# A change to a kernel

A Trainium2 kernel in raw Bass. Each change is traced through the code before it is run; then its result is given, and at the end why.

## The inputs

From the reference program:

~~~python
D_MODEL = 1024
BATCH = 1
SEQ = 256
DEPTH = 2
CHUNK = 64
N_MEM = 256
NORM_EPS = 1e-6
NEG_BIG = -1e30
GATE_CLIP = 60.0
MIX_WIDTH = D_MODEL
POOL_WIDTH = MIX_WIDTH // 2
POOL_WINDOWS = (2, 4, 8, 16)
POOL_GROUPS = len(POOL_WINDOWS)
POOL_GROUP_DIM = POOL_WIDTH // POOL_GROUPS
REC_WIDTH = MIX_WIDTH - POOL_WIDTH
REC_EXPAND = 128
REC_HEADS = REC_WIDTH // REC_EXPAND
REC_HEAD_DIM = REC_WIDTH // REC_HEADS
ATT_HEADS = 16
ATT_HEAD_DIM = MIX_WIDTH // ATT_HEADS
BAND_CHUNKS = 8
BAND = (BAND_CHUNKS + 1) * CHUNK
REL_CLIP = 256
MEM_HEADS = 4
MEM_HEAD_DIM = D_MODEL // MEM_HEADS
FF_DIM = 4 * D_MODEL
N_EVEN = (DEPTH + 1) // 2
N_ODD = DEPTH // 2
N_A_LAYERS = DEPTH // 2
N_B_LAYERS = DEPTH - N_A_LAYERS
HEAD_DIM = 64
SB_HEADS = D_MODEL // HEAD_DIM
SWA_Q_HEADS = D_MODEL // HEAD_DIM
SWA_KV_HEADS = 4
SWA_GROUP = SWA_Q_HEADS // SWA_KV_HEADS
WINDOW = 128
Q_BLOCK = 128
D_FF = 2816
ROPE_THETA = 10000.0
RMS_EPS = 1e-6
FFN_RES_SCALE = 0.5
def setup_inputs(seed=0):
    out = dict(first_inputs(seed))
    for name, value in second_inputs(seed + 1).items():
        if name != "x":
            out[name + "_2"] = value
    return out
def setup_inputs(seed=0):
    import zlib
    import numpy as np
    out = dict(_drawn_inputs(seed))
    spreads = {}
    factors = {'rec_out_gain': 2.774,
     'rel_bias': 4.163,
     'ffn1_norm_2': 8.0,
     'mix_norm_2': 8.0,
     'ffn2_norm_2': 8.0,
     'kv_norm_2': 8.0,
     'swa_sinks_2': 200.0,
     'final_norm_2': 23.749}
    for name, (base, spread) in spreads.items():
        noise = np.random.default_rng([zlib.crc32(name.encode()), seed]).standard_normal(out[name].shape)
        drawn = base * np.exp(spread * noise) if base else spread * noise
        out[name] = __import__('jax').numpy.asarray(drawn.astype(out[name].dtype))
    for name, factor in factors.items():
        out[name] = (out[name] * factor).astype(out[name].dtype)
    return out
~~~

## The kernel

This version passes the check below. Parts that the changes do not touch are left out, as marked.

~~~python
from contextlib import ExitStack
import numpy as np
import concourse.bass as bass
from concourse import mybir
P = 128
S = 256
TB = S // P
D = 1024
KT = D // P
CH = 256
RAW = 3
RING = 3
# ... lines 13 to 15 left out
LOWEST = -3e38
REL = 256
# ... lines 18 to 33 left out
        self.norm, self.rms, self.xn, self.turned, self.x, self.y = norm, rms, xn, turned, x, y
        self.chunk, self.copied, self.added = chunk, copied, added
        self.hid, self.hid_hi, self.up, self.head, self.ctx, self.rot, self.front, self.summed = hid, hid_hi, up, head, ctx, rot, front, summed
def constants():
# ... lines 38 to 43 left out
    for m in LEVELS:
        half = (i // m) % 2
# ... lines 46 to 50 left out
        same = (i[:, None] // (2 * m)) == (i[None, :] // (2 * m))
        pair.append(same & (half[:, None] == 0) & (half[None, :] == 1))
    t["span"] = np.concatenate(span, 1)
    t["pair"] = np.concatenate(pair, 1)
    tok = np.arange(S)
    pool = []
    for w in POOL_WINDOWS:
        for b in range(TB):
            tau = b * P + i[:, None]
            inside = (tau <= tok[None, :]) & (tau > tok[None, :] - w)
            count = np.minimum(tok + 1, w).astype(np.float32)[None, :]
            pool.append(inside / count - (tau == tok[None, :]))
    t["pool"] = np.concatenate(pool, 1)
    q = tok.reshape(TB, P)
    swa = []
    for b in range(TB):
# ... lines 67 to 69 left out
        swa.append(np.where((qq - kk >= 0) & (qq - kk < 128), 0.0, NEG)[:, seen])
    t["swa"] = np.concatenate(swa, 1)
    t["strict"] = (i[:, None] < i[None, :])
    half = 32
# ... lines 74 to 84 stand in the diff
    t["suffix"] = -1.0 * (i[:, None] >= i[None, :])
    t["minus"] = -np.ones((P, P))
    return {k: np.ascontiguousarray(v, dtype=np.float32) for k, v in t.items()}
def build(nc, a, out):
# ... lines 89 to 98 left out
    def sem(name):
        return ctx.enter_context(nc.semaphore(name))
    with ctx:
# ... lines 102 to 105 left out
        xn = sb("xn", [P, TB, D])
# ... lines 107 to 118 left out
        arena = sb("arena", [P, 15872])
        Y = ctx.enter_context(nc.psum_tensor("Y", [P, 4, 512], f32))
# ... lines 121 to 127 left out
        def tiles(ap, n):
            return ap.rearrange("p (a b) -> p a b", a=n)
# ... lines 130 to 155 left out
        qT, kT = (tiles(room(8 * S), 8) for _ in range(2))
# ... lines 157 to 172 left out
        turn_c = room(P)
        rot = [room(2 * S) for _ in range(2)]
# ... lines 175 to 192 left out
        cols_copied = sem("cols_copied")
        up_halved = sem("up_halved")
        half_done, half_copied, cols_added = sem("half_done"), sem("half_copied"), sem("cols_added")
# ... lines 196 to 226 left out
        stick_in, swa_in = sem("stick_in"), sem("swa_in")
# ... lines 228 to 250 left out
        probs_used = sem("probs_used")
        sink_ready = sem("sink_ready")
# ... lines 253 to 258 stand in the diff
        folded = sem("folded")
        fold_exp = sem("fold_exp")
# ... lines 261 to 268 left out
        def col(name, l, c, off=0):
            first = c * CH + off
            return weight(name, l).rearrange("(k p) n -> p k n", p=P)[:, :, bass.ds(first, CH)]
        def wide_col(name, l, c):
            part, first = c % 2 * 512, c // 2 * 512
            return weight(name, l)[part:part + 512, first:first + 512].rearrange("(k p) n -> p k n", p=P)
# ... lines 275 to 294 left out
        def halves(t, c):
            return t[:, 2 * c:2 * c + 2, :]
# ... lines 297 to 308 left out
        net = [("norm", "at"), ("even_cols", even_cols, even_to), ("even",), ("rows", "w_out_ab", 0),
# ... lines 310 to 329 left out
        def counts(s):
# ... lines 331 to 334 left out
            if s[0] == "meanwhile":
                keys = sum(spec[3] == "T" for spec in s[1])
# ... lines 337 to 356 left out
        before, so_far = [], dict(norm=0, rms=0, xn=0, turned=0, x=0, y=0, chunk=0, copied=0, hid=0,
# ... lines 358 to 367 left out
        for s, at in before:
# ... lines 369 to 376 left out
        def lagging(i):
            return net[i] == ("norm", "ahead") and net[i - 1] == ("post",)
        def roots_of(at):
            return 1 + [before[i][1] for i in range(len(net)) if lagging(i)].index(at)
# ... lines 381 to 398 left out
            return Y[:, i % 2, :]
        def value_banks(kind):
# ... lines 401 to 406 stand in the diff
            return C[:, i % 2 * 2:i % 2 * 2 + 2, :]
        def turn_bank(k):
# ... lines 409 to 423 left out
        def _(sp):
            def load(src, slot, at, first=False):
                if not first:
# ... lines 427 to 486 left out
        def _(pool):
# ... lines 488 to 499 left out
            for s, at in before:
                if s[0] == "even_cols":
                    pool.wait_ge(half_hi, HALVED)
                if s[0] in ("norm", "post", "even_cols", "meanwhile", "kv_cols") and s != ("norm", "same") and at.norm > 0:
# ... lines 504 to 518 left out
                elif s[0] == "kv_cols":
                    pool.wait_ge(x_ready, at.x)
                    for to, src in ((rope[:, 0, :], a["cos"]), (rope[:, 1, :], a["sin"]), (turn_c, a["turn"]),
# ... lines 522 to 527 stand in the diff
                        for odd in range(2):
                            pool.dma_start(kdup[64 * row:64 * row + 64, odd:4:2, :], kT[64 * odd:64 * odd + 64, 0:2, :]).then_inc(kdup_in, 16)
                    pool.wait_ge(sink_ready, 1)
# ... lines 531 to 536 left out
                    def times_cos(c):
                        if c < 2:
                            pool.wait_ge(cols_added, at.added + c + 1)
                        else:
                            pool.wait_ge(cols_copied, at.copied + c - 1)
                        pool.wait_ge(rotated, at.rot + c)
                        cos = rope[:, 0:1, :].broadcast_to([P, 2, S])
                        nc.gpsimd.tensor_tensor(tiles(rot[0], 2), halves(qT, c), cos, ALU.mult).then_inc(by_cos, 1)
# ... lines 545 to 554 left out
                elif s[0] == "att" and s[1] == "band":
# ... lines 556 to 559 left out
                    def load_bias(p):
# ... lines 561 to 563 left out
                        first = 2 * p * (2 * REL + 1) + REL - S + 1
                        for q, keys in ((0, S), (64, 192)):
                            src = bass.AP(table.tensor, first + q, [[1, 64], [2 * REL + 1, 2], [1, keys]])
                            pool.dma_start(to[q:q + 64, :, 0:keys], src).then_inc(bias_in[p % 2], 16)
# ... lines 568 to 573 left out
                elif s[0] == "att":
# ... lines 575 to 578 left out
                    nc.gpsimd.tensor_scalar(unseen_b[:], mask[:, 0:P], -1.0, -NEG, ALU.add, ALU.mult).then_inc(unseen_ready, 1)
                    nc.gpsimd.tensor_copy(ident_b[:], ident[:]).then_inc(unseen_ready, 1)
        @block.scalar
        def _(act):
            seq = [0]
            def again(ins):
                seq[0] += 1
                ins.then_inc(act_seq, 1)
                act.wait_ge(act_seq, seq[0])
# ... lines 588 to 656 left out
            def norm_hi(to, at, banks, blocks=range(TB)):
                for b in blocks:
                    for h in range(2):
                        act.wait_ge(xt_ready, at.turned + 2 * b + h + 1)
# ... lines 661 to 732 left out
            def copied(i, specs, to, at):
                if specs[i][3] == "W":
                    if to[i] is not None:
                        first = (i - 1) % 4
# ... lines 737 to 745 left out
                nc.scalar.activation(to[i], tiles(src, 2), f).then_inc(cols_copied, 1)
            def part_copied(i, kind, at):
                if i == 0:
                    return
                if i == 1:
                    act.wait_ge(chunk_done, at.chunk + 2)
                    for b in range(TB):
                        nc.scalar.activation(vt[:, b, 0:512], value_banks(kind)[b], ACT.Copy).then_inc(cols_copied, 1)
                elif PARTS[i][0] == "v":
                    act.wait_ge(chunk_done, at.chunk + i + 1)
                    nc.scalar.activation(qkv_to[i], tiles(part_bank(i), 2), ACT.Copy).then_inc(cols_copied, 1)
# ... lines 757 to 777 left out
            def kv_cols_(to, at):
                for i in range(2):
# ... lines 780 to 783 left out
                    if i == 0:
                        nc.scalar.activation(to[0], tiles(Y[:, 0, :], 2), ACT.Copy).then_inc(cols_copied, 1)
# ... lines 786 to 793 left out
            def relu_ff(at, roots):
                n = at.chunk
                def units(j, t=None):
                    step = (lambda v: v) if t is None else (lambda v: t * 3 + v)
                    if roots is None:
                        act.wait_ge(up_summed, step(at.summed + j))
                        nc.scalar.activation(relu[j % 3], total[j % 3], ACT.Relu).then_inc(cols_copied, 1)
                    act.wait_ge(cols_copied, step(at.copied + j + 1))
                    nc.scalar.activation(full[j % 3], relu[j % 3], ACT.Square)
                    nc.scalar.activation(hid_h[:, j % 3, :], relu[j % 3], ACT.Square).then_inc(hid_hi, 1)
                def last_unit(k):
                    j, part = N_REL - 1, slice(k * S, (k + 1) * S)
                    if roots is None:
                        act.wait_ge(up_summed, at.summed + j + k)
                        nc.scalar.activation(relu[j % 3][:, part], total[j % 3][:, part], ACT.Relu).then_inc(cols_copied, 1)
                    act.wait_ge(cols_copied, at.copied + j + k + 1)
# ... lines 810 to 813 left out
                if roots is None:
                    nc.scalar.activation(relu[0], front_bank, ACT.Relu).then_inc(cols_copied, 1)
                else:
                    act.wait_ge(roots_ready, roots_of(roots))
# ... lines 818 to 820 left out
                    last.then_inc(cols_copied, 1)
                act.wait_ge(cols_copied, at.copied + 1)
# ... lines 823 to 826 left out
                else:
                    for b in range(TB):
                        nc.scalar.activation(diagonal[:, b * P:(b + 1) * P], ident[:], ACT.Copy,
                                             scale=root(b, roots)).then_inc(roots_spread, 1)
                    front_out(at).then_inc(hid_hi, 1)
                    act.wait_ge(roots_spread, 3 * roots_of(roots))
# ... lines 833 to 849 left out
            def swiglu(at, roots):
                n = at.chunk
                def gate(j, t=None):
                    step = (lambda k, v: v) if t is None else (lambda k, v: t * k + v)
                    act.wait_ge(gate_summed, step(2, at.up + j))
                    nc.scalar.activation(relu[j % 2], total[0], ACT.Silu).then_inc(cols_copied, 1)
                hi(n + AHEAD)
                act.wait_ge(chunk_done, n + 1)
                if roots is None:
                    nc.scalar.activation(relu[0], Y[:, 0, :], ACT.Silu).then_inc(cols_copied, 1)
                else:
                    act.wait_ge(roots_ready, roots_of(roots))
                    for b in range(TB):
                        part = slice(b * S, (b + 1) * S)
                        last = nc.scalar.activation(relu[0][:, part], Y[:, 0, part], ACT.Silu, scale=root(b, roots))
                    last.then_inc(cols_copied, 1)
                    for b in range(TB):
                        nc.scalar.activation(diagonal[:, b * P:(b + 1) * P], ident[:], ACT.Copy,
                                             scale=root(b, roots)).then_inc(roots_spread, 1)
                hi(n + 1 + AHEAD)
                def three(j, t=None):
                    b = n + 2 + 3 * j + AHEAD
                    hi(b, t)
                    if j == 0 and roots is not None:
                        act.wait_ge(roots_spread, 3 * roots_of(roots))
                        nc.scalar.activation(spread, Y[:, 3, 0:S], ACT.Copy).then_inc(spread_copied, 1)
                    gate(j + 1, t)
                    if j == 0:
                        front_out(at).then_inc(front_hi, 1)
                    hi(b + 1, t)
                    hi(b + 2, t)
                three(0)
                with nc.scalar.Fori(0, GLU_TURNS) as t:
                    for j in range(1, 3):
                        three(j, t)
                for j in range(1 + 2 * GLU_TURNS, N_GLU - 1):
                    three(j)
# ... lines 887 to 933 left out
            def exps(kind, p, at):
# ... lines 935 to 940 left out
                for h in (2 * p, 2 * p + 1):
                    act.wait_ge(scores_scaled, h0 + h + 1)
                    for b, (first, end) in enumerate(SEEN_BLOCKS if kind == "band" else ((0, P + 1), (P + 1, SINKED))):
                        j = 2 * h + b
                        last = nc.scalar.activation(probs[p % 3][:, h % 2, first:end], seen[h % 4][:, first:end], ACT.Exp, scale=-1.0,
                                                    bias=a_stat[:, 0, j:j + 1], accum_out=a_stat[:, 1, j:j + 1])
                    last.then_inc(probs_ready, 1)
            def swa(to, at):
                n = at.chunk
                def query(c):
                    act.wait_ge(chunk_done, n + c + 1)
                    if c < 2:
# ... lines 953 to 958 stand in the diff
                hi(n + 3)
                exps("swa", 0, at)
# ... lines 961 to 1126 left out
        def _(dve):
            V = nc.vector
            seq = [0]
            def again(ins):
                seq[0] += 1
                ins.then_inc(dve_seq, 1)
                dve.wait_ge(dve_seq, seq[0])
# ... lines 1134 to 1196 left out
            def norm_lo(to, at, banks, blocks=range(TB), some=range(2)):
                h, l = (mem_h, mem_l) if to == "mem" else (at_h, at_l)
                for b in blocks:
                    for k in some:
                        dve.wait_ge(at_hi, at.turned + 2 * b + k + 1)
# ... lines 1202 to 1223 left out
            def post_add(b):
                V.tensor_tensor(x[:, b, :], x[:, b, :], xn[:, b, :], ALU.add).then_inc(x_ready, 1)
# ... lines 1226 to 1243 left out
            def y_added(at):
# ... lines 1245 to 1252 left out
                V.scalar_tensor_tensor(x[:, 1, :], xn[:, 1, :], r, x[:, 1, :], ALU.mult, ALU.add).then_inc(x_ready, 1)
# ... lines 1254 to 1296 left out
            def add_last(factor, at, then):
# ... lines 1298 to 1302 left out
                V.scalar_tensor_tensor(x[:, 1, low], Y[:, 2, :], factor, x[:, 1, low], ALU.mult, ALU.add).then_inc(x_half, 1)
# ... lines 1304 to 1306 left out
                V.scalar_tensor_tensor(x[:, 1, high], Y[:, 3, :], factor, x[:, 1, high], ALU.mult, ALU.add).then_inc(x_ready, 1)
# ... lines 1308 to 1315 left out
                V.scalar_tensor_tensor(r, part, 3.0, guess, ALU.add, ALU.mult).then_inc(last_r, 1)
# ... lines 1317 to 1332 left out
            def add(factor, at, blocks=range(TB)):
                for b in blocks:
# ... lines 1335 to 1338 left out
                    V.scalar_tensor_tensor(x[:, b, :], Y[:, 2 * b:2 * b + 2, :].rearrange(flat), factor, x[:, b, :],
                                           ALU.mult, ALU.add).then_inc(x_ready, 1)
# ... lines 1341 to 1343 left out
            def added(i, to, at):
                dve.wait_ge(half_copied, at.added + i + 1)
                V.tensor_tensor(to[i], two_banks(i)[:, :, S:2 * S], to[i], ALU.add).then_inc(cols_added, 1)
            def part_added(i, k, kind, at):
                dve.wait_ge(half_copied, at.added + 2 * (i - 2) + k + 1)
                to, parts, size = qkv_half(i, k, kind)
                V.scalar_tensor_tensor(to, parts[1], size, to, ALU.mult, ALU.add).then_inc(cols_added, 1)
# ... lines 1351 to 1353 left out
            def relu_ff(at, roots):
                n = at.chunk
                by_token = spread[:, None, :].broadcast_to([P, 2, S])
                def units(j, t=None):
# ... lines 1358 to 1360 left out
                    else:
                        V.reduce_sum(tiles(total[j % 3], 2), halves_of(j % 2), X).then_inc(up_summed, 1)
                        dve.wait_ge(up_summed, (at.summed + j) if t is None else t * 3 + (at.summed + j))
                        if j == 1:
                            dve.wait_ge(spread_copied, roots_of(roots))
                        V.scalar_tensor_tensor(tiles(relu[j % 3], 2), tiles(total[j % 3], 2), 0.0, by_token,
                                               ALU.max, ALU.mult).then_inc(cols_copied, 1)
# ... lines 1368 to 1370 left out
                def last_sum(k):
# ... lines 1372 to 1378 left out
                    if roots is not None:
                        dve.wait_ge(up_summed, at.summed + j + k)
                        V.scalar_tensor_tensor(relu[j % 3][:, k * S:(k + 1) * S], part, 0.0, spread,
                                               ALU.max, ALU.mult).then_inc(cols_copied, 1)
# ... lines 1383 to 1402 left out
                with nc.vector.Fori(0, REL_TURNS, 2) as t:
                    for j in range(1, 7):
                        two(j, t)
                for j in range(1 + 3 * REL_TURNS, N_REL - 1):
                    two(j)
            def swiglu(at, roots):
                n = at.chunk
                def units(j, t=None):
                    step = (lambda k, v: v) if t is None else (lambda k, v: t * k + v)
                    dve.wait_ge(chunk_done, step(6, n + 3 * j + 1))
                    V.reduce_sum(tiles(total[1], 2), halves_of(1), X).then_inc(up_summed, 1)
                    dve.wait_ge(cols_copied, step(2, at.copied + j + 1))
                    dve.wait_ge(up_summed, step(2, at.summed + j))
                    up = total[1]
                    if roots is not None:
# ... lines 1418 to 1427 left out
                dve.wait_ge(cols_copied, at.copied + 1)
                if roots is None:
                    V.tensor_tensor(full[0], Y[:, 1, :], relu[0], ALU.mult).then_inc(front_ready, 1)
                else:
                    for b in range(TB):
                        part, j = slice(b * S, (b + 1) * S), 2 * roots.rms + b
# ... lines 1434 to 1436 left out
                def gate(j, t=None):
                    step = (lambda k, v: v) if t is None else (lambda k, v: t * k + v)
                    dve.wait_ge(chunk_done, step(6, n + 3 * j))
                    if j >= 2:
                        dve.wait_ge(cols_copied, step(2, at.copied + j))
                    if roots is None:
# ... lines 1443 to 1446 left out
                    if j == 1 and t is None:
                        dve.wait_ge(spread_copied, roots_of(roots))
                    V.tensor_tensor(tiles(total[0], 2), tiles(total[0], 2), by_token, ALU.mult).then_inc(gate_summed, 1)
                def spread_silu(j, t=None):
                    step = (lambda k, v: v) if t is None else (lambda k, v: t * k + v)
                    dve.wait_ge(cols_copied, step(2, at.copied + j + 1))
                    V.tensor_tensor(tiles(relu[j % 2], 2), tiles(relu[j % 2], 2), by_token, ALU.mult).then_inc(silu_spread, 1)
                def three(j, t=None):
# ... lines 1455 to 1459 left out
                    if roots is not None:
                        spread_silu(j + 1, t)
                    lo(b + 1, t)
                    units(j + 1, t)
                    lo(b + 2, t)
                three(0)
                with nc.vector.Fori(0, GLU_TURNS) as t:
                    for j in range(1, 3):
                        three(j, t)
                for j in range(1 + 2 * GLU_TURNS, N_GLU - 1):
                    three(j)
# ... lines 1471 to 1516 left out
            def maxima(kind, p, at, bank):
# ... lines 1518 to 1521 left out
                for h in (2 * p, 2 * p + 1):
# ... lines 1523 to 1525 left out
                    for b, (first, end) in enumerate(SEEN_BLOCKS):
                        if kind == "band":
                            added, size, least = bias[p % 2][:, h % 2 * S + (1 - b) * P:h % 2 * S + S], -1.0, -LOWEST
                            to = seen[h % 4][:, first:end]
                        else:
                            added, size, least = mask[:, first:end], -0.125, sinks[:, 16 + h:17 + h]
# ... lines 1532 to 1546 left out
            def swa(at):
                n, bank = at.chunk, lambda h: C[:, h % 2, :]
                def query_added(c):
                    dve.wait_ge(half_copied, at.added + c + 1)
                    V.tensor_tensor(q_to[c], key_banks(c)[:, :, S:2 * S], q_to[c], ALU.add).then_inc(cols_added, 1)
# ... lines 1552 to 1603 left out
            def keeps(p):
                for h in (2 * p, 2 * p + 1):
                    dve.wait_ge(soft_ready, h + 1)
                    V.scalar_tensor_tensor(pair_pr[p % 3][:, h % 2, :], stick_bank(h)[:, 0:SEEN], 0.0, band_sc[h % 4],
                                           ALU.max, ALU.add).then_inc(keep_ready, 1)
# ... lines 1609 to 1615 left out
            def att(kind, at):
                if kind == "band":
                    dve.wait_ge(bias_masked, 2)
                for j in range(15):
# ... lines 1620 to 1640 left out
                        part_added(j, 0, kind, at)
                    if j == 11 and kind == "band":
# ... lines 1643 to 1660 stand in the diff
            def rope_keys(at):
                dve.wait_ge(swa_in, 16 * 5)
                V.tensor_scalar(sinks[:, 16:32], sinks[:, 0:16], -1.0, None, ALU.mult).then_inc(sink_ready, 1)
                rope_(kT, 0, at.rot - 1, 2)
            def kv_cols_(at):
                norm_scale("same", at)
# ... lines 1667 to 1670 left out
            def even_cols_(n, at):
                f = f_t.rearrange(flat)
                by_block = lambda t: t[:, None, :].broadcast_to([P, TB, 512])
                for i in range(n):
# ... lines 1675 to 1683 left out
                    elif i == 3:
                        dve.wait_ge(cols_copied, at.copied + 4)
# ... lines 1686 to 1704 left out
                    elif i == 8:
                        dve.wait_ge(gates_ln, 1)
                        dve.wait_ge(keys_shared, 1)
                        V.tensor_tensor(f, soft_f, xn[:, 0, :], ALU.add).then_inc(decays_ready, 1)
# ... lines 1709 to 1714 left out
            def even(at):
# ... lines 1716 to 1719 left out
                for l in range(2 + len(LEVELS)):
# ... lines 1721 to 1735 left out
                    if l >= 1:
                        dve.wait_ge(level_score, l + 1)
                        bank = 2 * (l % 2)
                        if l == 1:
                            V.tensor_copy(score[2], tiles(C[:, bank, :], 4)).then_inc(level_used, 1)
                        else:
                            pairs = pair_c[:, (l - 2) * P:(l - 1) * P].bitcast(i32)[:, None, :].broadcast_to([P, 4, P])
                            dve.wait_ge(level_used, l)
                            for b in range(TB):
                                last = V.copy_predicated(score[b], pairs, tiles(C[:, bank + b, :], 4))
# ... lines 1746 to 1752 left out
                again(V.tensor_scalar(h_stat[:, 3, :], h_stat[:, 0, :], 1.0 / P, EPS, ALU.mult, ALU.add))
                newton(h_stat[:, 2, :], h_stat[:, 3, :], [h_stat[:, k, :] for k in range(4, 7)])
                for b in range(TB):
                    r = h_stat[:, 6, 4 * b:4 * b + 4][:, :, None].broadcast_to([P, 4, P])
                    again(V.tensor_tensor(tiles(xn[:, b, 0:512], 4), tiles(C[:, 2 + b, :], 4), r, ALU.mult))
# ... lines 1758 to 1763 left out
                        lo(at.chunk + 1 + AHEAD)
            V.memset(zeros[:], 0.0).then_inc(zeros_set, 1)
            V.memset(first_rows[0:P - 1, :], 0.0).then_inc(first_rows_cleared, 1)
            for i, (s, at) in enumerate(before):
                if s == ("norm", "same"):
                    rope_keys(at)
                elif s == ("norm", "ahead"):
                    (last, last_at) = before[i - 1]
                    if lagging(i):
                        post_lagging(last_at, at, Y if net[i + 1][0] == "relu_ff" else C, net[i - 2][0] == "rows")
                    else:
                        add_ahead(last[1], last_at, at, net[i + 1][0] == "swa")
                elif s[0] in ("post", "add") and net[i + 1][0] == "norm":
                    continue
                elif s == ("norm", "out"):
                    add_last(before[i - 1][0][1], before[i - 1][1], at)
# ... lines 1780 to 1783 left out
                elif s[0] == "add":
                    add(s[1], at)
# ... lines 1786 to 1793 left out
                elif s[0] == "rows":
                    cols(2 if s[1] == "w_out_ab" else 0, 2 if net[i + 1][0] == "post" else 3, at)
                elif s[0] == "relu_ff":
                    relu_ff(at, before[i - 1][1] if lagging(i - 1) else None)
                elif s[0] == "swiglu":
                    swiglu(at, before[i - 1][1] if lagging(i - 1) else None)
                elif s[0] == "swa":
                    swa(at)
                elif s[0] == "att":
                    att(s[1], at)
                elif s[0] == "even":
                    even(at)
        @block.tensor
        def _(pe):
            mm = nc.tensor.matmul
            def split_ready(n, t=None):
                pe.wait_ge(lo_split, n + 1 if t is None else t * 6 + (n + 1))
            def front_part(n, h, l, b, to, split, passes=(0, 2, 1), end=None):
# ... lines 1812 to 1814 left out
                for j in passes:
# ... lines 1816 to 1819 left out
                    for k in range(KT):
# ... lines 1821 to 1823 left out
                        last = mm(to[:, b * S:(b + 1) * S], still[:, k, part], moving[:, k, :],
# ... lines 1825 to 1886 left out
            def two_chunk(n, hl, banks, turned=None, some=range(2)):
                split_ready(n)
                if turned is not None:
                    pe.wait_ge(at_lo, turned)
# ... lines 1891 to 1951 left out
            def col_halves(n, bank, at=None):
                wh, wl = (w[:, n, :].rearrange("p (k c) -> p k c", k=KT) for w in (w_hi, w_lo))
                for i in range(2):
                    part = slice(i * P, (i + 1) * P)
                    for step, (half, j) in enumerate(((0, 0), (1, 0), (0, 2), (0, 1), (1, 2), (1, 1))):
# ... lines 1957 to 1960 left out
                        if at is not None:
                            pe.wait_ge(at_lo if j == 2 else at_hi, at.turned - 4 + 2 * i + half + 1)
# ... lines 1963 to 1981 left out
            def cols(specs, at, some=None):
                for i in range(len(specs)) if some is None else some:
                    kind, src = specs[i][3:]
                    h, l = (mem_h, mem_l) if src == "mem" else (at_h, at_l)
                    if kind == "W":
                        if i >= 4 and i % 2 == 0:
                            keys = sum(spec[3] == "T" for spec in specs)
                            if keys > 0 and specs is not even_cols:
                                pe.wait_ge(cols_added, at.added + min(i - 1, keys))
                            else:
                                pe.wait_ge(cols_copied, at.copied + i - 2)
                        wide_chunk(at.chunk + i, h, l, C[:, i // 2 * 2 % 4:i // 2 * 2 % 4 + 2, :], i % 2)
                        continue
                    if specs is not even_cols:
                        if i >= 2:
                            pe.wait_ge(cols_added, at.added + i - 1)
# ... lines 1998 to 2000 left out
                    if i >= 4:
                        pe.wait_ge(cols_copied, at.copied + i - 3)
# ... lines 2003 to 2006 left out
            def meanwhile(specs, at):
                n = len(specs) if len(specs) == 2 else len(specs) - 1
                pe.wait_ge(cols_copied, at.copied)
                pe.wait_ge(cols_added, at.added)
# ... lines 2011 to 2057 left out
            def spread_roots(at):
                pe.wait_ge(roots_spread, 3 * roots_of(at) - 1)
                mm(Y[:, 3, 0:S], all_ones, diagonal, start=True, stop=True).then_inc(roots_spread, 1)
            def relu_ff(at, same, lag):
# ... lines 2062 to 2072 left out
                if same:
                    pe.wait_ge(cols_added, at.added)
# ... lines 2075 to 2108 left out
            def last_rows(n, h, l):
                wh, wl = (w[:, n % RING, :].rearrange("p (k c) -> p k c", k=2) for w in (w_hi, w_lo))
                for half, done in ((0, half_summed), (1, chunk_done)):
                    for k in range(2):
                        for still, moving, j in ((h[k], wh, 0), (h[k], wl, 1), (l[k], wh, 2)):
                            last = mm(Y[:, 2 + half, :], still[:, P:2 * P], moving[:, k, half * 512:(half + 1) * 512],
                                      start=False, stop=k == 1 and j == 2)
                    last.then_inc(done, 1)
            def swiglu(at, same, final, lag):
                n = at.chunk
                h, l = (mem_h, mem_l) if same else (at_h, at_l)
                hl = mem_hl if same else at_hl
# ... lines 2121 to 2130 left out
                    row_chunk(n + 3 * N_GLU - 1 if end else n + 3 * j + 4, *hidden(j % 2), t is None and j == 0, end, t, blocks, parts)
                split = at.turned - 4
                if same:
# ... lines 2134 to 2140 stand in the diff
                if lag is not None:
                    front_part(n, h, l, 1, Y[:, 0, :], split, (0, 1), 2)
                    front_part(n + 1, h, l, 0, Y[:, 1, :], split, (1,))
# ... lines 2144 to 2148 left out
                    front_part(n + 1, h, l, 1, Y[:, 1, :], split).then_inc(chunk_done, 1)
                pair_chunk(n + 2, hl, 0)
                if lag is not None:
# ... lines 2152 to 2159 stand in the diff
                with nc.tensor.Fori(0, GLU_TURNS) as t:
                    for j in range(1, 3):
# ... lines 2162 to 2177 left out
            def mem_att(specs, at):
                h0 = at.head
                def mem_scores(i):
                    pe.wait_ge(cols_added, at.added + i + 1)
# ... lines 2182 to 2188 left out
                def mem_turn(k):
                    pe.wait_ge(probs_scaled, h0 + k + 1)
                    pe.wait_ge(cols_added, at.added + 3)
# ... lines 2192 to 2196 left out
                def mem_context(k):
                    pe.wait_ge(probs_copied, h0 + k + 1)
                    for half in range(2):
                        for kb in range(2):
                            first = k * S + half * P
# ... lines 2202 to 2205 left out
                pe.wait_ge(cols_copied, at.copied)
# ... lines 2207 to 2222 left out
            def scores(kind, p, at, bank):
                for b, (first, end) in enumerate(SEEN_BLOCKS):
                    for h in (2 * p, 2 * p + 1):
                        keys = half_of(kT, h) if kind == "band" else kdup[64 * (h % 2):64 * (h % 2) + 64, h // 4, :]
# ... lines 2227 to 2230 left out
            def turns(p, at, probs=swa_pr):
                for h in (2 * p, 2 * p + 1):
# ... lines 2233 to 2235 left out
                    for k in range(3):
                        first = k * P + (k > 0 and probs is swa_pr)
                        last = nc.tensor.transpose(C[:, 2 + h % 2, k * P:(k + 1) * P],
                                                   probs[p % 3][:, h % 2, first:first + P], ident[:])
                    last.then_inc(probs_turned, 1)
            def context(p, to, value, used):
                for kb in range(2):
                    for h in (2 * p, 2 * p + 1):
                        last = mm(to[64 * (h % 2):64 * (h % 2) + 64, kb * P:S], vt[:, kb, value(h) * 64:value(h) * 64 + 64],
# ... lines 2245 to 2247 left out
            def swa(at):
                n = at.chunk
                split = at.turned - 4
                def query(c, half):
                    if half == 0:
# ... lines 2253 to 2263 stand in the diff
                        pe.wait_ge(kdup_in, 64)
                    if p >= 1:
# ... lines 2266 to 2272 left out
                        pe.wait_ge(ctx_lo, at.ctx + p - 1)
                    context(p, att_bank(p), lambda h: h // 4, probs_used)
# ... lines 2275 to 2281 stand in the diff
                    row_chunk(n + 4 + r, [att_pair(0, 2 * r + k) for k in range(2)], [att_pair(1, 2 * r + k) for k in range(2)],
                              r == 0, r == 3, blocks=[b])
# ... lines 2284 to 2291 left out
                turn(0)
# ... lines 2293 to 2295 left out
                turn(1)
                pair_scores(1)
                query(2, 1)
                pair_scores(2)
# ... lines 2300 to 2313 stand in the diff
                part_rows(0, 0)
                pair_scores(6)
# ... lines 2316 to 2344 left out
            def suffixes(p):
                if p == 0:
                    pe.wait_ge(sums_rounded, 1)
                for h in (2 * p, 2 * p + 1):
                    to = stick_bank(h)
                    for part, done, end in ((keep_h[p % 2][:, h % 2, :], keep_hi, False),
                                            (keep_l[p % 2][:, h % 2, :], keep_lo, True)):
                        pe.wait_ge(done, h + 1)
# ... lines 2353 to 2356 left out
            def att(kind, specs, at):
# ... lines 2358 to 2362 left out
                for j in range(14):
                    if j < 2:
                        if j == 0:
                            if kind == "band":
                                pe.wait_ge(cols_added, a0 - 1)
                            wide_front(n, at, value_banks(kind), kind == "stick")
                    elif j < 10:
                        for i in range(2):
                            if j >= 3:
                                pe.wait_ge(cols_added, a0 + 2 * (j - 3) + i + 1)
                            elif i == 1:
                                pe.wait_ge(cols_copied, c0 + 2)
                            two_chunk(n + j, at_hl, [Y[:, k, :] for k in range(2)], some=[i])                                 .then_inc(half_done if i == 0 else chunk_done, 1)
                    elif j < 12:
                        pe.wait_ge(cols_added, a0 + 15 + j % 2)
                        col_chunk(n + j, specs[j][3], at_h, at_l, part_bank(j))
                    else:
                        if j == 12:
                            pe.wait_ge(cols_copied, c0 + 4)
                            pe.wait_ge(ctx_lo, at.ctx + 5)
                        att_rows(j - 12)
                    for p in CONTEXTS_BEHIND.get(j, ()):
                        pe.wait_ge(cols_copied, c0 + p // 2 + 1)
# ... lines 2386 to 2391 left out
                    if j in SCORES_BEHIND:
                        p = SCORES_BEHIND[j]
                        pe.wait_ge(cols_added, a0 + p // 2 * 4 + 4)
# ... lines 2395 to 2403 left out
                        else:
                            turns(TURNS_BEHIND[j], at, pair_pr)
# ... lines 2406 to 2417 stand in the diff
                pe.wait_ge(x_ready, at.x)
                two_block(n + 1, at_hl, key_banks(1), 0, split, [0])
# ... lines 2420 to 2426 left out
            def even_cols_(specs, at):
                for i in range(len(specs)):
                    cols(specs, at, [i])
                    if i == 3:
                        pe.wait_ge(cols_copied, at.copied + 1)
                        norm(at, Y)
                    elif i == 6:
                        pe.wait_ge(at_lo, at.turned + 4)
                        pe.wait_ge(pool_in, 32)
                        pe.wait_ge(cols_copied, at.copied + 6)
# ... lines 2437 to 2454 left out
            def even(at):
# ... lines 2456 to 2480 left out
                pe.wait_ge(cols_copied, at.copied)
# ... lines 2482 to 2489 left out
                for l in range(1, 2 + len(LEVELS)):
# ... lines 2491 to 2502 left out
                    bank = 2 * (l % 2)
                    for b in range(1 if l == 1 else TB):
                        for h in range(4):
                            keys = qk[:, h, 0:P] if l == 1 else qk[:, h, b * P:(b + 1) * P]
# ... lines 2507 to 2588 left out
~~~

## The check

Each version is built for the chip and then run in the instruction-level simulator with its race detector on. The run must end, and the outputs must be finite and agree with the reference within bounds. A version can fail by a data race, a semaphore race, a deadlock, NaN or inf, wrong values, a read of memory that it has not written, or a refusal by the build. The simulator fills memory that was never written with NaN and refuses most reads of bytes that still belong to an earlier tile.

## Change 1, to the kernel above

~~~diff
--- before.py
+++ after.py
@@ -74,11 +74,11 @@
     freq = np.float32(10000.0) ** (-np.arange(half, dtype=np.float32) / np.float32(half))
     ang = tok.astype(np.float32)[None, :] * freq[:, None].astype(np.float32)
     t["cos"] = np.tile(np.cos(ang), (4, 1))
-    t["sin"] = np.tile(np.sin(ang), (4, 1))
+    t["sin"] = np.tile(np.concatenate([-np.sin(ang), np.sin(ang)], 0), (2, 1))
     turn = np.zeros((P, P))
     for d in range(P):
         if d % 64 < half:
-            turn[d + half, d] = -1.0
+            turn[d + half, d] = 1.0
         else:
             turn[d - half, d] = 1.0
     t["turn"] = turn
@@ -253,6 +253,7 @@
         ctx_hi, ctx_lo = sem("ctx_hi"), sem("ctx_lo")
         turned, rotated = sem("turned"), sem("rotated")
         by_cos = sem("by_cos")
+        keys_swapped, queries_swapped = sem("keys_swapped"), sem("queries_swapped")
         kdup_in, sinks_put = sem("kdup_in"), sem("sinks_put")
         unseen_ready = sem("unseen_ready")
         z_ready = sem("z_ready")
@@ -401,6 +402,11 @@
             return [Y[:, 1, :], C[:, 0, :]] if kind == "stick" else [C[:, b, :] for b in range(TB)]
         def key_banks(i):
             return Y[:, 2 * i:2 * i + 2, :]
+        def other_half(t, c, q):
+            first = 32 * (q + 1 - 2 * (q % 2))
+            return halves(t, c)[first:first + 32, :, :].rearrange("p a b -> p (a b)")
+        def swapped(c):
+            return xn[:, 0, (c - 2) * 512:(c - 1) * 512]
         def first_halves(at):
             return 8 if at.added == att_added[1] else 0
         def two_banks(i):
@@ -522,6 +528,9 @@
                                     (mask, a["swa"]),
                                     (sinks[:, 0:16], a["swa_sinks_2"][0].partition_broadcast(P))):
                         pool.dma_start(to, src).then_inc(swa_in, 16)
+                    pool.wait_ge(cols_added, at.added + 1)
+                    for q in range(4):
+                        pool.dma_start(rot[1][32 * q:32 * q + 32, :], other_half(kT, 0, q)).then_inc(keys_swapped, 16)
                 elif s[0] == "swa":
                     pool.wait_ge(rotated, at.rot)
                     for row in range(2):
@@ -953,6 +962,9 @@
                         nc.scalar.activation(to[c], key_banks(c)[:, :, 0:S], ACT.Copy).then_inc(half_copied, 1)
                     else:
                         nc.scalar.activation(to[c], tiles(part_bank(c), 2), ACT.Copy).then_inc(cols_copied, 1)
+                        act.wait_ge(cols_copied, at.copied + c - 1)
+                        for q in range(4):
+                            act.dma_start(swapped(c)[32 * q:32 * q + 32, :], other_half(qT, c, q)).then_inc(queries_swapped, 16)
                 hi(n + 2)
                 query(0)
                 query(1)
@@ -1643,18 +1655,24 @@
                         contexts(4, at, kind)
                     lo(at.chunk + j + AHEAD)
             def rope_(t, c, done, bank=None):
-                turned_to = Y[:, c if bank is None else bank, :]
                 cos, sin = (rope[:, i:i + 1, :].broadcast_to([P, 2, S]) for i in range(2))
-                dve.wait_ge(turned, done + c + 1)
+                by_sin = swapped(c) if t is qT and c >= 2 else rot[1]
+                if t is kT:
+                    V.tensor_tensor(tiles(rot[0], 2), halves(t, c), cos, ALU.mult)
+                    dve.wait_ge(keys_swapped, 64)
+                    other = rot[1]
+                elif c >= 2:
+                    dve.wait_ge(queries_swapped, 64 * (c - 1))
+                    other = swapped(c)
+                else:
+                    dve.wait_ge(turned, c + 1)
+                    other = Y[:, bank, :]
                 if c >= 1:
                     dve.wait_ge(rotated, done + c)
+                again(V.tensor_tensor(tiles(by_sin, 2), tiles(other, 2), sin, ALU.mult))
                 if t is qT:
-                    again(V.tensor_tensor(tiles(rot[1], 2), tiles(turned_to, 2), sin, ALU.mult))
                     dve.wait_ge(by_cos, c + 1)
-                else:
-                    V.tensor_tensor(tiles(rot[0], 2), halves(t, c), cos, ALU.mult)
-                    again(V.tensor_tensor(tiles(rot[1], 2), tiles(turned_to, 2), sin, ALU.mult))
-                V.tensor_tensor(halves(t, c), tiles(rot[0], 2), tiles(rot[1], 2), ALU.add).then_inc(rotated, 1)
+                V.tensor_tensor(halves(t, c), tiles(rot[0], 2), tiles(by_sin, 2), ALU.add).then_inc(rotated, 1)
             def key_added(to, at):
                 dve.wait_ge(half_copied, at.added + 1)
                 V.tensor_tensor(to, key_banks(1)[:, :, S:2 * S], to, ALU.add).then_inc(cols_added, 1)
@@ -2134,7 +2152,7 @@
                     pe.wait_ge(cols_copied, at.copied)
                 front_part(n, h, l, 0, Y[:, 0, :], split, range(3))
                 if same:
-                    rope_keys(at)
+                    pe.wait_ge(cols_added, at.added)
                 front_part(n + 1, h, l, 0, Y[:, 1, :], split, (0, 2))
                 if not same:
                     turn_block(1, at.xn, C)
@@ -2152,8 +2170,6 @@
                     spread_roots(lag)
                 front_turn(at)
                 pair_chunk(n + 3, hl, 1)
-                if at.rot > 0:
-                    pe.wait_ge(rotated, at.rot)
                 if lag is not None:
                     pe.wait_ge(spread_copied, roots_of(lag))
                 down(0)
@@ -2253,11 +2269,10 @@
                         pe.wait_ge(rotated, at.rot + c - 1)
                     col_chunk(n + c, "T", at_h, at_l, part_bank(c), some=[half])
                 def turn(c):
-                    if c < 2:
-                        pe.wait_ge(cols_added, at.added + c + 1)
-                    else:
-                        pe.wait_ge(cols_copied, at.copied + c - 1)
-                    rope_(qT, c, c % 2)
+                    if c == 0:
+                        pe.wait_ge(swa_in, 16 * 5)
+                    pe.wait_ge(cols_added, at.added + c + 1)
+                    mm(Y[:, c, :], turn_c, halves(qT, c), start=True, stop=True).then_inc(turned, 1)
                 def pair_scores(p):
                     pe.wait_ge(rotated, at.rot + p // 2 + 1)
                     if p == 0:
@@ -2275,7 +2290,7 @@
                 def part_rows(r, b):
                     if r == 0:
                         if b == 0:
-                            pe.wait_ge(rotated, at.rot + 4)
+                            pe.wait_ge(cols_copied, at.copied + 2)
                         else:
                             pe.wait_ge(ctx_lo, at.ctx + 5)
                     pe.wait_ge(ctx_lo, at.ctx + 2 * r + 2)
@@ -2300,14 +2315,12 @@
                 query(3, 0)
                 turns(0, at)
                 pair_scores(3)
-                turn(2)
                 turns(1, at)
                 query(3, 1)
                 pair_context(0)
                 pair_scores(4)
                 turns(2, at)
                 pair_context(1)
-                turn(3)
                 pair_context(2)
                 pair_scores(5)
                 turns(3, at)
@@ -2406,12 +2419,6 @@
                 for b in range(TB):
                     for r in (2, 3):
                         att_rows(r, [b])
-            def rope_(t, c, bank):
-                mm(Y[:, bank, :], turn_c, halves(t, c), start=True, stop=True).then_inc(turned, 1)
-            def rope_keys(at):
-                pe.wait_ge(cols_added, at.added)
-                pe.wait_ge(swa_in, 16 * 5)
-                rope_(kT, 0, 2)
             def kv_cols_(at):
                 n, split = at.chunk, at.turned - 4
                 front_part(n, at_h, at_l, 0, Y[:, 0, :], split, (0, 2, 1))
~~~

### Trace

1. The hunks in order.
 - Constants: `t["sin"]` becomes [-sin, sin] tiled twice, and `turn` becomes an all-positive swap.
 - New semaphores `keys_swapped` and `queries_swapped`.
 - Helpers `other_half` (32-partition source) and `swapped(c)` (512 columns of `xn[:, 0]`).
 - Pool, kv_cols: four DMAs from kT into `rot[1]` after `cols_added`.
 - Act, swa: four DMAs from qT into `swapped(c)` for c = 2, 3.
 - DVE `rope_`: keys take no turn bank, and the wait on `turned` stays only for queries 0 and 1.
 - PE swiglu: `rope_keys` becomes a wait on `cols_added`, and a `rotated` wait goes.
 - PE swa: turns 2 and 3 go, turn 0 gains the `swa_in` wait, and the wait before the first rows changes.
 - PE helper functions are removed.

2. Are the signs still right? `ang` is 32 x 256, the concatenation has 64 rows, and tiling gives 128. With `turn[d + half, d] = 1.0`, output row d is q[d+32] for d % 64 < 32 and q[d-32] otherwise. Multiplying by -sin in the low half and +sin in the high half reproduces the old rotation. Values agree.

3. Does `other_half` pick the right rows? `first = 32 * (q + 1 - 2 * (q % 2))` gives 32, 0, 96, 64 for q = 0..3. The destinations are rows 0, 32, 64, 96, so each 64-row head has its halves exchanged. The source is [32, 2, 256] flattened to [32, 512], matching `rot[1]` with 2*S = 512 columns. `swapped(2)` is columns 0:512 of `xn[:, 0]` and `swapped(3)` is 512:1024. Shapes and bounds hold, and SBUF-to-SBUF DMA without cast is legal on both queues.

4. Key swap semaphores: four DMAs give 4 x 16 = 64, and `dve.wait_ge(keys_swapped, 64)` needs all of them. This semaphore serves no other transfer. The Pool waits `cols_added, at.added + 1`, which `key_added` raises after the kT write, so the DMA reads finished keys. The rope's final write to kT follows the 64, so the DMA has read its source by then. That part is ordered.

5. What orders DVE's own read of kT? Before the change the kT path was
`dve.wait_ge(turned, done + c + 1)` and then `V.tensor_tensor(tiles(rot[0], 2), halves(t, c), cos, ALU.mult)`. `turned` came from a PE matmul that had itself waited on `cols_added, at.added`. So the DVE, before reading kT, learned through PE that its own `key_added` had completed.
 After the change the branch begins with
`V.tensor_tensor(tiles(rot[0], 2), halves(t, c), cos, ALU.mult)` and only then `dve.wait_ge(keys_swapped, 64)`. The wait that carries completion of the kT write now stands behind the first read of kT.

6. Does some earlier wait in `rope_keys` close it? The lines ahead are `dve.wait_ge(swa_in, 16 * 5)` and the `sinks` tensor_scalar with `.then_inc(sink_ready, 1)`. The five `swa_in` DMAs are issued by Pool before `pool.wait_ge(cols_added, at.added + 1)`, so 80 on `swa_in` says nothing about the key write. The sinks op is followed by no wait. Neither covers the add `V.tensor_tensor(to, key_banks(1)[:, :, S:2 * S], to, ALU.add).then_inc(cols_added, 1)`.

7. Is program order on the same engine enough? The Trainium skill's VectorE page says the DRAIN does not make a same-engine read-after-write safe, and that a semaphore is needed. The kernel follows the same rule: `again(...)` precedes the read of `by_sin`, and `dve.wait_ge(up_summed, ...)` follows a DVE reduce. An intervening DVE op, such as the sinks scaling, hid staleness in that page's measurement, but it creates no semaphore order for a race detector. A few lines of the DVE's `kv_cols_` after `norm_scale("same", at)` are left out, and an own-engine wait there after the add could close the gap. No printed line does.

8. The `rot[0]` write before the wait has its later reader behind `again(...)` on the following DVE op, whose completion counter follows both. `rot[1]` is updated in place from itself by sin, after the DMA count, and that is elementwise on the same addresses. No overlap fault there.

9. Query swaps: act copies qT c, then `act.wait_ge(cols_copied, at.copied + c - 1)` gives +1 for c = 2 and +2 for c = 3, matching its own increments. Rope c = 2 waits 64 and c = 3 waits 128. Can the second set of DMAs fill the first count? The chunk of query 3 waits for `rotated` at `at.rot + 2` (queries 0 and 1 only), and PE reaches `query(3, 1)` before `pair_scores(4)`, the first point that demands `at.rot + 3`. The printed lines therefore do not force rope 2 to finish before the query 3 DMAs start. The skill's DMA page warns that two DMAs in flight on one semaphore can satisfy the earlier threshold early. The DVE and act order inside swa is left out, so an indirect order through the probabilities is possible. This is a second exposure, later in the kernel than step 5.

10. Turns 0 and 1: `turn(c)` writes `Y[:, c, :]` after `cols_added + c + 1`, and rope waits `turned` at 1 and 2. The keys no longer raise `turned`, so the counts match. `Y[:, bank, :]` depends on the hidden caller's bank, which old queries 2 and 3 (written to `c % 2`) also needed, giving 0 and 1. The `swa_in` wait of the removed `rope_keys` is restored at c == 0, before `turn_c` is read.

11. Removed PE waits: in swiglu the key turn used Y bank 2, which now has no reader from the rope, so `rotated` protects nothing there. For `part_rows(0, 0)` banks 0 and 1 were read by ropes 0 and 1, and `pair_scores(2)` already waits `at.rot + 2`. The new `cols_copied, at.copied + 2` covers the act copies of queries 2 and 3. With the removed turns, ropes 2 and 3 no longer read those banks.

12. Could it hang? The Pool DMA waits on the DVE key add, DVE waits on that DMA, and PE's wait on `cols_added` is raised before the rope. No cycle appears in the printed lines.

13. Weighing: the arithmetic, shapes and banks hold. The earliest exposed place is the key rope, where DVE reads kT with no wait covering its own `key_added` write. The shared `queries_swapped` count comes later and depends on hidden order. The forecast is an unordered access to kT reported as a data race, with the hidden `kv_cols_` lines as the main doubt.

Verdict before the run: it fails with a data race (chance of passing: 36 in 100).

### Result

The version failed with a data race.

~~~text
RaceCondition: Single-core race (core 0)
READ(arena) without proper synchronization with prior op WRITE(arena) which is DVE instruction #942, but this READ is only synchronized with DVE instructions through #936.
Prior Instruction I-4563 : DVE TensorTensor wait:S[half_copied]>=49 out=[dt.float32@arena_set+2048:[[15872, 128], [1, 512]]] in=[dt.float32@Y_set+1280:[[2048, 128], [512, 2], [1, 256]], dt.float32@arena_set+2048:[[15872, 128], [1, 512]]] op=AluOpType.add  update:S[cols_added]++1
Current Instruction I-4568 : DVE TensorTensor out=[dt.float32@arena_set+13260:[[15872, 128], [1, 512]]] in=[dt.float32@arena_set+2048:[[15872, 128], [1, 512]], dt.float32@arena_set+12620:[[15872, 128], [0, 2], [1, 256]]] op=AluOpType.mult 
~~~

## Trying a fix

Step 5 found it: I-4568 reads kT at arena+2048 for the cosine product before any wait covers I-4563, the `cols_added` write. Waiting on `keys_swapped` first supplies that order through Pool. Step 9's shared `queries_swapped` needs the first 64 landed before query 3's transfers.

~~~diff
--- before.py
+++ after.py
@@ -964,4 +964,6 @@
                         nc.scalar.activation(to[c], tiles(part_bank(c), 2), ACT.Copy).then_inc(cols_copied, 1)
                         act.wait_ge(cols_copied, at.copied + c - 1)
+                        if c == 3:
+                            act.wait_ge(queries_swapped, 64)
                         for q in range(4):
                             act.dma_start(swapped(c)[32 * q:32 * q + 32, :], other_half(qT, c, q)).then_inc(queries_swapped, 16)
@@ -1659,6 +1661,6 @@
                 by_sin = swapped(c) if t is qT and c >= 2 else rot[1]
                 if t is kT:
+                    dve.wait_ge(keys_swapped, 64)
                     V.tensor_tensor(tiles(rot[0], 2), halves(t, c), cos, ALU.mult)
-                    dve.wait_ge(keys_swapped, 64)
                     other = rot[1]
                 elif c >= 2:
~~~

Pool issues the key transfers only after `cols_added` counts the kT add, so 64 on `keys_swapped` orders both DVE products after it. Query 3's increments now follow the 64 that rope 2 counts. Neither wait depends on work behind it, so no cycle appears. The remaining doubt is reuse of `rot[1]` and `xn[:, 0]` by the transfers, whose earlier users are partly left out. A pass is more likely than not. Chance of passing: 66 in 100.

The patched version passed the check.

The run confirms that the key order closes the reported race and that no other fault shows; the patched version was not run on a chip. The patch cures the fault. It gives up the overlap of the cosine product with the key transfers, which a DVE wait on `cols_added` would keep, and holds ACT until query 2's transfers land. No run tested `act.wait_ge(queries_swapped, 64)` alone, so its need is not proven.

## Why change 1 failed

The rule comes from the message, and the Trainium skill's VectorE page agrees: the drain does not make a same-engine read-after-write safe. The old `dve.wait_ge(turned, done + c + 1)` protected these lines through PE's wait on `cols_added`. For a chip it is unclear (not run): that page measured one intervening DVE op as removing the staleness, and the `sinks` scaling, printed between, is likely such an op.

The trace in hindsight. The forecast was right, and steps 5, 6 and 7 decided it.

Step 7 left the omitted `kv_cols_` lines open, and the message settles that no wait there orders the pair. Step 10's bank argument and step 9's doubt about the order inside `swa` rested on left-out lines.

Step 9's possible second fault, one `queries_swapped` count for two sets of DMAs, was not reported before the key race ended the first run. In the patched version query 3's increments come after the 64 that rope 2 counts, so they are safe by order. Both hunks ran together, so whether the left-out order already sufficed stays open.

To carry over. When a cross-engine step is replaced and its wait removed or moved, check whether that wait also told an engine that its own earlier write was complete, and whether a read now stands before the new wait.
